# A change to a kernel

A Trainium2 kernel in Tile. Each change is traced through the code before it is run; then its result is given, and at the end why.

## The inputs

From the reference program:

~~~python
D_MODEL = 1024
BATCH = 1
SEQ = 512
DEPTH = 2
DEC_BATCH = 8
DEC_SEQ = 1
PAST_LEN = 1024
PAGE_SIZE = 128
N_EVEN = (DEPTH + 1) // 2
N_ODD = DEPTH // 2
EPS = 1e-6
W_A = D_MODEL
CONV_W = 3
H_B = 16
HD_B = 64
W_B = H_B * HD_B
DIL_PATTERNS = ((128, 1), (512, 4), (2048, 16))
MAX_WINDOW = 2048
POOL_SIZES = (2, 4, 8, 16)
N_POOL = 4
W_C = D_MODEL
G_C = W_C // N_POOL
POOL_MAX = 16
H_D = 4
DK_D = 256
DV_D = 256
W_D = H_D * DV_D
RET_CHUNK = 128
kernel_name = 'hybrid_conv_dilattn_pool_retention_step'
_drawn_inputs = setup_inputs
def setup_inputs(seed: int = 0) -> dict:
    key = jax.random.key(seed)
    keys = jax.random.split(key, 32)
    cnt = [0]
    def nrm(shape, s):
        kk = keys[cnt[0]]
        cnt[0] += 1
        return jax.random.normal(kk, shape, jnp.float32) * s
    d = D_MODEL
    wb = min(MAX_WINDOW, PAST_LEN)
    in_e = 4 * W_A + 4 * W_B
    in_o = 2 * W_C + 2 * H_D * DK_D + 2 * W_D
    return {
        'x_prompt': nrm((BATCH, SEQ, d), 1.0),
        'x_sample': nrm((DEC_BATCH, DEC_SEQ, d), 1.0),
        'c_prompt': nrm((BATCH, d), 1.0),
        'c_sample': nrm((DEC_BATCH, d), 1.0),
        'state_conv': nrm((N_EVEN, DEC_BATCH, CONV_W - 1, W_A), 1.0),
        'cache_win_k': nrm((N_EVEN, DEC_BATCH, wb, H_B, HD_B), 1.0),
        'cache_win_v': nrm((N_EVEN, DEC_BATCH, wb, H_B, HD_B), 1.0),
        'state_pool': nrm((N_ODD, DEC_BATCH, POOL_MAX - 1, W_C), 1.0),
        'state_ret': nrm((N_ODD, DEC_BATCH, H_D, DK_D, DV_D), 0.1),
        'norm_e': 1.0 + nrm((N_EVEN, d), 0.02),
        'ada_w_e': nrm((N_EVEN, d, 3 * d), 0.3 * d ** -0.5),
        'ada_b_e': nrm((N_EVEN, 3 * d), 0.02),
        'w_in_e': nrm((N_EVEN, d, in_e), d ** -0.5),
        'conv_w': nrm((N_EVEN, CONV_W, W_A), CONV_W ** -0.5),
        'conv_b': nrm((N_EVEN, W_A), 0.02),
        'w_out_e': nrm((N_EVEN, W_A + W_B, d), (W_A + W_B) ** -0.5),
        'norm_o': 1.0 + nrm((N_ODD, d), 0.02),
        'ada_w_o': nrm((N_ODD, d, 3 * d), 0.3 * d ** -0.5),
        'ada_b_o': nrm((N_ODD, 3 * d), 0.02),
        'w_in_o': nrm((N_ODD, d, in_o), d ** -0.5),
        'pool_w': nrm((N_ODD, N_POOL, G_C, G_C), G_C ** -0.5),
        'pool_scale': 1.0 + nrm((N_ODD, W_C), 0.1),
        'w_out_o': nrm((N_ODD, W_C + W_D, d), (W_C + W_D) ** -0.5),
        'norm_f': 1.0 + nrm((d,), 0.02),
    }
def setup_inputs(seed=0):
    import zlib
    import numpy as np
    out = dict(_drawn_inputs(seed))
    spreads = {}
    factors = {'cache_win_k': 3.881,
     'cache_win_v': 2.883,
     'conv_b': 27.84,
     'pool_scale': 7.287,
     'norm_f': 8.485}
    for name, (base, spread) in spreads.items():
        noise = np.random.default_rng([zlib.crc32(name.encode()), seed]).standard_normal(out[name].shape)
        drawn = base * np.exp(spread * noise) if base else spread * noise
        out[name] = __import__('jax').numpy.asarray(drawn.astype(out[name].dtype))
    for name, factor in factors.items():
        out[name] = (out[name] * factor).astype(out[name].dtype)
    return out
~~~

## The kernel

This version passes the check below. Parts that the changes do not touch are left out, as marked.

~~~python
import heapq
from collections import deque
from contextlib import ExitStack
import numpy as np
import concourse.bass as bass
import concourse.tile as tile
from concourse import mybir
from concourse._compat import with_exitstack
F32 = mybir.dt.float32
F32R = mybir.dt.float32r
ACTF = mybir.ActivationFunctionType
ALU = mybir.AluOpType
AX = mybir.AxisListType
PSUM = bass.MemoryType.PSUM
P = 128
D = 1024
KT = D // P
S = 512
NB = 8
T = S + NB
H0 = 256
EPS = 1e-6
NEG = 1e30
H_B = 16
H_D = 4
C_ID = 0
C_BD = 128
C_KDEC = 385
C_RC = 401
C_BCL = 465
C_BCR = 593
C_MV = 657
C_SV = 665
C_S8 = 669
C_W = 677
# ... lines 36 to 38 left out
    def logc(d, longest):
        c = ((d >= 0) & (d <= 128)).astype(np.float64)
        c += (d >= 0) & (d % 4 == 0) & (d <= 512)
        c += (d >= 0) & (d % 16 == 0) & (d <= longest)
        return np.where(c > 0, np.log(np.maximum(c, 1.0)), -NEG)
    p = np.arange(P)
    d = p[:, None] + 384 - np.arange(S)[None, :]
    bias = slopes[:, None, None] * d[None] - logc(d, 2048)[None]
    bias = np.where(logc(d, 2048)[None] <= -NEG, NEG, bias)
    small = np.zeros((P, C_W))
    small[:, C_ID:C_ID + P] = np.eye(P)
    b_, h_ = p // H_B, p % H_B
    half, row = (p // 32) % 2, p % 32
    jj, bb = np.arange(64) // NB, np.arange(64) % NB
    small[:, C_BCL:C_BCL + P] = (h_[:, None] % 2) == (p[None, :] // 64)
    small[:, C_BCR:C_BCR + 64] = (b_[:, None] == bb[None, :]) & (h_[:, None] // 2 == jj[None, :])
    small[:, C_MV:C_MV + 8] = row[:, None] == 8 * half[:, None] + np.arange(8)[None, :]
    small[:, C_SV:C_SV + 4] = (p // 32)[:, None] == np.arange(4)[None, :]
    small[:, C_S8:C_S8 + 8] = (p[:, None] == 32 * (np.arange(8) % 4)[None, :] + np.arange(8)[None, :])
    dd = np.concatenate([128 - p, 512 - 4 * np.arange(96), 1024 - 16 * np.arange(32), [0]])
    small[:, C_BD:C_BD + 257] = -slopes[p % H_B][:, None] * dd[None] + logc(dd, 1024)[None]
    for h in range(H_D):
        for jb in range(4):
            small[:, C_KDEC + 4 * h + jb] = np.exp((S - 1.0 - (jb * P + p)) * log_g[h])
    for g, w in enumerate((2, 4, 8, 16)):
        small[:, C_RC + 16 * g:C_RC + 16 * g + 16] = 1.0 / np.minimum(w, np.arange(16) + 1.0)[None]
    e = np.arange(640)[None, :] - 128 - p[:, None]
    dec = np.where(e >= 0, np.exp(np.maximum(e, 0)[None] * log_g[:, None, None]), 0.0)
    return {
        "c_bias": bias.astype(np.float32),
        "c_small": small.astype(np.float32),
        "c_dec": dec.astype(np.float32),
    }
@with_exitstack
def hybrid_kernel(ctx: ExitStack, tc: tile.TileContext, a, o):
    nc = tc.nc
    H1A, H1B, DV, DK = 10, 2, 9, 10
    n_made = [0]
    def mk(pool, shape, dt, tag, bufs=None):
        n_made[0] += 1
        return pool.tile(shape, dt, name=f"{tag}_{n_made[0]}", tag=tag, bufs=bufs)
    cp = ctx.enter_context(tc.tile_pool(name="cp", bufs=1))
    tp = ctx.enter_context(tc.tile_pool(name="tp", bufs=52))
    vp = ctx.enter_context(tc.tile_pool(name="vp", bufs=4))
    wp = ctx.enter_context(tc.tile_pool(name="wp", bufs=4))
    bp = ctx.enter_context(tc.tile_pool(name="bp", bufs=3))
    mmp = ctx.enter_context(tc.tile_pool(name="mmp", bufs=2, space=PSUM))
    auxp = ctx.enter_context(tc.tile_pool(name="auxp", bufs=4, space=PSUM))
    dram = ctx.enter_context(tc.tile_pool(name="dr", bufs=1, space=bass.MemoryType.DRAM))
    def tt(n=T, dt=F32, p=P):
        n_made[0] += 1
        return tp.tile([p, 530], dt, name=f"t_{n_made[0]}", tag="t")[:, 0:n]
    def tr(n=T):
        return tt(n, F32R)
    def t4(p=P, dt=F32):
        n_made[0] += 1
        return vp.tile([p, D], dt, name=f"v_{n_made[0]}", tag="v")
    def big():
        return mk(bp, [P, 2048], F32, "big")
    def mm2():
        return mk(mmp, [P, 2, 512], F32, "mm")
    def aux(shape):
        return mk(auxp, shape, F32, "aux")
    def p2(t):
        return t[:, 0:S].rearrange("p (a b) -> p a b", a=2)
    def p4(t):
        return t[:, 0:S].rearrange("p (a b) -> p a b", a=4)
    def flat(t):
        return t.rearrange("p a b -> p (a b)")
    def act(out, in_, func=ACTF.Copy, bias=None, scale=1.0, accum_out=None):
        kw = {}
        if bias is not None:
            kw["bias"] = bias
        if accum_out is not None:
            kw["accum_out"] = accum_out
        return nc.scalar.activation(out=out, in_=in_, func=func, scale=scale, **kw)
    def vcopy(out, in_):
        return nc.vector.tensor_copy(out, in_)
    def vtt(out, in0, in1, op):
        return nc.vector.tensor_tensor(out=out, in0=in0, in1=in1, op=op)
    def stt(out, in0, scalar, in1, op0, op1):
        return nc.vector.scalar_tensor_tensor(out=out, in0=in0, scalar=scalar, in1=in1, op0=op0, op1=op1)
    def vts(out, in0, s1, s2, op0, op1=None):
        if op1 is None:
            return nc.vector.tensor_scalar(out=out, in0=in0, scalar1=s1, scalar2=None, op0=op0)
        return nc.vector.tensor_scalar(out=out, in0=in0, scalar1=s1, scalar2=s2, op0=op0, op1=op1)
    def load(out, in_):
        return nc.sync.dma_start(out=out, in_=in_)
    def mm(out, lhsT, rhs, start, stop):
        nc.tensor.matmul(out, lhsT=lhsT, rhs=rhs, start=start, stop=stop)
    def f(x):
        return x.bitcast(F32)
    def lo_of(lo, x, hi):
        vtt(lo, x, f(hi), ALU.subtract)
    def hilo(x, n=T):
        hi, lo = tr(n), tr(n)
        act(hi, x)
        lo_of(lo, x, hi)
        return hi, lo
    def hilo_later(dt, x, n=T):
        hi, lo = tr(n), tr(n)
        act(hi, x)
        at(dt, lo_of, lo, x, hi)
        return hi, lo
    now, seqn = [0], [0]
    timed, side, fill, aside = [], [], deque(), deque()
    def at(dt, fn, *args):
        seqn[0] += 1
        heapq.heappush(timed, (now[0] + dt, seqn[0], fn, args))
    def put(fn, *args, after=0):
        seqn[0] += 1
        heapq.heappush(side, (now[0] + after, seqn[0], fn, args))
    def put_fill(fn, *args, after=0):
        fill.append((now[0] + after, fn, args))
    def put2(fn, *args):
        aside.append((fn, args))
    def tick():
        now[0] += 1
        while timed and timed[0][0] <= now[0]:
            _, _, fn, args = heapq.heappop(timed)
            fn(*args)
        if side and side[0][0] <= now[0]:
            _, _, fn, args = heapq.heappop(side)
            fn(*args)
        elif fill and fill[0][0] <= now[0]:
            _, fn, args = fill.popleft()
            fn(*args)
        if aside and now[0] % 2 == 0:
            fn, args = aside.popleft()
            fn(*args)
    def drain():
        while timed or side or fill or aside:
            tick()
    csm = cp.tile([P, C_W], F32, name="csm")
    ident = csm[:, C_ID:C_ID + P]
    zer = cp.tile([P, P], F32, name="zer")
    eps = cp.tile([P, 1], F32, name="eps")
    on_d = cp.tile([P, P], F32, name="on_d")
    pv = cp.tile([P, 104], F32, name="pv")
    scT = cp.tile([P, KT, 32], F32, name="scT")
    mA = [cp.tile([P, KT, 9], F32, name=f"mA{i}") for i in range(2)]
    mS = [cp.tile([P, KT, 10], F32, name=f"mS{i}") for i in range(2)]
    mG = [cp.tile([P, KT, 9], F32, name=f"mG{i}") for i in range(2)]
    bsc = [cp.tile([P, KT], F32, name=f"bsc{i}") for i in range(2)]
    zs = [cp.tile([P, 64, NB], F32, name="zs0"), cp.tile([P, 48, NB], F32, name="zs1")]
    sgs = [cp.tile([P, 16, NB], F32, name=f"sgs{i}") for i in range(2)]
# ... lines 185 to 189 left out
    PV = {"norm0": 0, "ada0": 8, "cw": 32, "cb": 56, "norm1": 64, "ada1": 72, "ps": 96}
    def pvc(name, j):
        return pv[:, PV[name] + j:PV[name] + j + 1]
# ... lines 193 to 210 left out
    def w_raw():
        i = n_raw[0]
        if i < len(seq):
            n_raw[0] += 1
            it = seq[i]
            r = mk(wp, [P, KT, P], F32, "wraw", 4)
            load(r, w_in[it[1]][it[2]] if it[0] == "z" else w_out[it[1]][it[2], it[3]])
            raws.append(r)
    def w_hi():
        if n_split[0] < len(seq):
            n_split[0] += 1
            r = raws.popleft()
            hi = mk(wp, [P, KT, P], F32R, "whi", 3)
            act(hi, r)
            split.append([hi, None, r, []])
    def w_lo(parts=(0, 1)):
        if split and len(split[-1][3]) < 2:
            hi, _, r, done = split[-1]
            if split[-1][1] is None:
                split[-1][1] = mk(wp, [P, KT, P], F32R, "wlo", 3)
            for i in parts:
                c = slice(4 * i, 4 * i + 4)
                lo_of(split[-1][1][:, c], r[:, c], hi[:, c])
                done.append(i)
    def take_w(expect):
        assert seq[cur[0]] == expect, (seq[cur[0]], expect)
        cur[0] += 1
        return split.popleft()
    def mm3(ps, w, k, hh, hl, first, last, halves=(0, 1), end=T):
        hi, lo = w[0][:, k, :], w[1][:, k, :]
        for n, (wt, rhs) in enumerate(((hi, hh), (hi, hl), (lo, hh))):
            st, sp = first and n == 0, last and n == 2
            if 0 in halves:
                mm(ps[:, 0, 0:H0], wt, rhs[:, 0:H0], st, sp)
            if 1 in halves:
                mm(ps[:, 1, 0:end - H0], wt, rhs[:, H0:end], st, sp)
    def advance(k):
        if k == 1 or (k == 5 and n_split[0] < cur[0] + 2):
            w_hi()
        if k in (3, 6):
            w_lo((0,))
        if k in (4, 7):
            w_lo((1,))
        if k in (5, 7) and n_raw[0] < n_split[0] + 4:
            w_raw()
    def product(expect, ps, hs, first=True, last=True, end=T):
        w = take_w(expect)
        for k in range(KT):
            mm3(ps, w, k, hs[k][0], hs[k][1], first and k == 0, last and k == KT - 1, end=end)
            advance(k)
            tick()
    def sample_z(layer, m, ps):
        vcopy(zs[layer][:, m, :], ps[:, 1, H0:H0 + NB])
    def z_tile(layer, m, h, end=T):
        ps = mm2()
        product(("z", layer, m), ps, h, end=end)
        return ps
    def ada_load(layer, kind, j):
        raw = big().rearrange("p (k s c) -> p k s c", k=KT, s=2)
        load(raw, a["ada_" + "eo"[layer]][j if kind == "ss" else KT + j])
        return raw
    def ada_mm(raw):
        ps = aux([P, 2, P])
        for k in range(KT):
            g = 32 * (k % 4)
            mm(ps[g:g + 32], scT[:, k, :], raw[:, k], k < 4, k >= 4)
        md = mk(cp, [P, 2, P], F32, "md", 2)
        act(md, ps)
        return md
    def ada_fin(layer, kind, j, md):
# ... lines 281 to 287 left out
        if kind == "ss":
            vts(mS[layer][:, j, 0:9], m[:, 0, :], pvc(f"ada{layer}", j), None, ALU.add)
            vts(mA[layer][:, j, :], m[:, 1, :], bsc[layer][:, j:j + 1], pvc(f"norm{layer}", j), ALU.add, ALU.mult)
        else:
            for s in range(2):
                vts(mG[layer][:, 2 * j + s, :], m[:, s, :], pvc(f"ada{layer}", 16 + 2 * j + s), None, ALU.add)
    def ada_two(layer, kind, j, raws):
        ps = aux([P, 4, P])
        for c, raw in enumerate(raws):
            for k in range(KT):
                g = 32 * (k % 4)
                mm(ps[g:g + 32, 2 * c:2 * c + 2], scT[:, k, :], raw[:, k], k < 4, k >= 4)
        md = tt(4 * P).rearrange("p (s c) -> p s c", s=4)
        act(md, ps)
        put_fill(ada_two_fin, layer, kind, j, md, after=2)
    def ada_two_fin(layer, kind, j, md):
        pt = aux([P, 4, P])
# ... lines 305 to 310 left out
        def cols(t, c, n):
            return t[:, c:c + n].unsqueeze(2).to_broadcast([P, n, 9])
# ... lines 313 to 320 left out
    def h_full(layer, j, xp, xs):
        x = tt()
        vtt(x[:, S:T], xs, mA[layer][:, j, 0:NB], ALU.mult)
        vtt(x[:, S:T], x[:, S:T], mS[layer][:, j, 0:NB], ALU.add)
        act(x[:, 0:S], xp, ACTF.Identity, scale=mA[layer][:, j, 8:9], bias=mS[layer][:, j, 8:9])
        return x
    def rms_sums(parts, n=T):
        blocks = [c * P for c in range(n // P)] + ([n - P] if n % P else [])
        pc = aux([P, len(blocks)])
        for i, c in enumerate(blocks):
            for k, sq in enumerate(parts):
                mm(pc[:, i:i + 1], sq[:, c:c + P], on_d[:, 0:1], k == 0, k == len(parts) - 1)
        return pc
    def rms_roots(pc, scale=1.0):
        rc = mk(cp, [P, 5], F32, "rc", 2)[:, 0:pc.shape[1]]
        act(rc, pc, ACTF.Sqrt, bias=eps[:, 0:1], scale=scale)
        nc.vector.reciprocal(rc, rc)
        return rc
    def rms_rows(rc, r):
        pr, n = aux([P, S]), r.shape[1]
        for i in range(4):
            mm(pr[:, i * P:(i + 1) * P], rc[:, i:i + 1].to_broadcast([P, P]), ident, True, True)
        act(r[:, 0:S], pr)
        if n > S:
            pr = aux([P, n - S])
            mm(pr, rc[:, 4:5].to_broadcast([P, P]), ident[:, P - n + S:P], True, True)
            vcopy(r[:, S:n], pr)
    warm = cp.tile([P, 1], F32, name="warm")
# ... lines 349 to 364 left out
    for layer in range(2):
        o0 = PV[f"ada{layer}"] + 8
        vts(bsc[layer], pv[:, o0:o0 + 8], 1.0, None, ALU.add)
    def keep_warm(x, n):
        ps = aux([P, H0])
        for _ in range(n):
            mm(ps, ident, x[:, 0:H0], True, True)
# ... lines 372 to 387 left out
    def first_two(k):
        if not w01:
            w01.extend((take_w(seq[0]), take_w(seq[1])))
        for w, ps in zip(w01, ps01):
            mm3(ps, w, k, h0[k][0], h0[k][1], k == 0, k == KT - 1)
# ... lines 393 to 418 left out
    QL = (0, 128, 256, 256)
    ada_w = {}
    scores = tt(256).rearrange("p (t b h) -> p t b h", t=2, b=NB)
    qdr = dram.tile([KT, NB, P], F32, name="qdr")
    Q0 = 5
    v_next = []
    def head_pair(p):
        st = {}
        def v_out(vf):
            pt = aux([P, 4, P])
            for i in range(4):
                nc.tensor.transpose(pt[:, i, :], vf[:, i * P:(i + 1) * P], ident)
            return lambda: v_rows(pt)
        def v_rows(pt):
            vtm = tt(S)
            act(vtm, flat(pt))
            at(1, load, wv[:, :, p * P:(p + 1) * P], p4(vtm))
            vhl = t4(dt=F32R).rearrange("p (a e l d) -> p a e l d", a=4, e=2, l=2)
            vte = vtm.rearrange("p (a e d) -> p a e d", a=4, e=2)
            act(vhl[:, :, :, 0, :], vte)
            at(2 if p == 0 else 7, lo_of, vhl[:, :, :, 1, :], vte, vhl[:, :, :, 0, :])
            st["v"] = vhl
        def k_split(kf):
            kh, kl = tr(S), tr(S)
            act(kh, kf)
            at(2, lo_of, kl, kf, kh)
            st["k"] = (kh, kl)
        def q_rows():
            pq = aux([NB, P])
            nc.tensor.transpose(pq, zs[0][:, 32 + p, :], ident)
            qt = tt(P, p=NB)
            act(qt, pq)
            at(1, load, qdr[p], qt)
            at(4, q_load)
        def window_load():
            kw = big().rearrange("p (t b d) -> p t b d", t=2, b=NB)
            c = a["cache_win_k"][0].rearrange("b s h d -> s b (h d)")[:, :, p * P:(p + 1) * P]
            load(kw[:, 0], c[896:1024])
            load(kw[0:96, 1], c[512:896].rearrange("(n s) b d -> n s b d", s=4)[:, 0])
            load(kw[96:128, 1], c[0:512].rearrange("(n s) b d -> n s b d", s=16)[:, 0])
            st["kw"] = kw
            ada_w[p] = ada_load(1, "ss", p)
            if p % 2:
                at(20 if p < KT - 1 else 28, put_fill, ada_two, 1, "ss", p - 1, (ada_w[p - 1], ada_w[p]))
        def q_load():
            st["qb"] = t4().rearrange("p (b d) -> p b d", b=NB)
            load(st["qb"], qdr[p].partition_broadcast(P))
            for t in range(2):
                at(11 + 4 * t, put2, window_scores, t, st["kw"])
        def score(blocks):
            if blocks[0] == 0:
# ... lines 470 to 474 left out
            for qb in blocks:
                N = max(H0, (qb + 1) * P)
# ... lines 477 to 483 left out
            for qb in blocks:
                for e in range(2):
                    soft(e, qb, out[e, qb])
        def soft(e, qb, s):
            if qb == 0:
                st["mn", e], st["ls", e] = mk(cp, [P, 4], F32, "mn", 4), mk(cp, [P, 4], F32, "ls", 4)
# ... lines 490 to 493 left out
            nc.vector.tensor_tensor_reduce(
                out=sb, in0=s[:, 0:n], in1=bt[e][:, S - n:S], scale=1.0, scalar=3e38, op0=ALU.add, op1=ALU.min,
                accum_out=mn,
            )
# ... lines 498 to 500 left out
        def norm(e, qb):
            ls, sb = st["ls", e][:, qb:qb + 1], st["E", e][qb]
            nc.vector.reciprocal(ls, ls)
            if qb % 2:
                act(sb, sb, ACTF.Copy, scale=ls)
            else:
                vts(sb, sb, ls, None, ALU.mult)
        groups = (((0, 0), (1, 0), (2, 0), (3, 0)), ((1, 1), (2, 1), (3, 1)), ((3, 3), (2, 2), (3, 2)))
        def turns(g):
            n = len(groups[g]) * P
            eps_ = [aux([P, S]) for _ in range(2)]
            for e in range(2):
                for c, blk in enumerate(groups[g]):
                    nc.tensor.transpose(
                        eps_[e][:, c * P:(c + 1) * P], st["E", e][blk[0]][:, blk[1] * P:(blk[1] + 1) * P], ident
                    )
            later = v_next.pop()() if g == 0 and v_next else None
            for e in range(2):
                ep = eps_[e]
# ... lines 520 to 527 left out
        def weigh(e, jb):
# ... lines 529 to 532 left out
            for m in range(2):
                mm(
                    st["ov", e][:, q0:S], st["v"][:, jb, e].rearrange("p a d -> p (a d)"),
                    st["T", e, g][m][:, c0:c0 + S - q0], jb == 0 and m == 0, jb == 3 and m == 1,
                )
            if jb == 3:
# ... lines 539 to 547 left out
        def window_scores(t, kw):
            vtt(kw[:, t], kw[:, t], st["qb"], ALU.mult)
            at(1, window_sums, t, kw)
        def window_sums(t, kw):
            nc.vector.tensor_reduce(
                out=scores[:, t, :, 2 * p:2 * p + 2], in_=kw[:, t].rearrange("p b (h d) -> p b h d", d=64),
                op=ALU.add, axis=AX.X,
            )
        vps = ps01[0] if p == 0 else z_tile(0, 48 + p, h0)
        vf = tt(S)
        act(p2(vf), vps[:, :, 0:H0])
        sample_z(0, 48 + p, vps)
        if p:
            v_next.append(lambda: v_out(vf))
        else:
            put_fill(lambda: v_out(vf)(), after=2)
        kps = ps01[1] if p == 0 else z_tile(0, 40 + p, h0)
        kf = tt(S)
        act(p2(kf), kps[:, :, 0:H0])
        sample_z(0, 40 + p, kps)
        at(1, load, o["k_t"][p], kf)
        at(3, k_split, kf)
        gps = z_tile(0, 56 + p, h0)
        sg = tt(S)
        act(p2(sg), gps[:, :, 0:H0], ACTF.Silu)
        sample_z(0, 56 + p, gps)
        st["sg"] = sg
        bt = [tt(S) for _ in range(2)]
        for e in range(2):
            load(bt[e], a["c_bias"][2 * p + e])
        at(5, window_load)
        qps = z_tile(0, 32 + p, h0)
        qh, ql = tr(S), tr(S)
        st["q"] = (qh, ql)
        act(p2(qh), qps[:, :, 0:H0], ACTF.Copy, scale=-0.125)
        def q_lo():
            stt(p2(ql), qps[:, :, 0:H0], -0.125, p2(f(qh)), ALU.mult, ALU.subtract)
            sample_z(0, 32 + p, qps)
        at(1, q_lo)
        for blocks, n in (((0, 1), 0), ((2, 3), 4)):
            put(score, blocks, after=Q0 + n)
        for g, n in enumerate((11, 13, 16)):
            put(turns, g, after=Q0 + n)
        for e, ticks in ((0, (18, 19, 20, 21)), (1, (22, 23, 24, 26))):
            for i, n in enumerate(ticks):
                put(weigh, e, i, after=Q0 + n)
    T2 = [(tr(S), tr(S)) for _ in range(2)]
    for x in T2[0] + T2[1]:
        nc.gpsimd.memset(f(x[:, 0:P]), 0.0)
    scv = cp.tile([P, KT, NB, 2], F32, name="scv")
    for p in range(KT):
        if p == 6:
            load(scv, a["conv_t"])
        head_pair(p)
    uc = mk(cp, [P, KT, 15 + NB], F32, "uc", 1)[:, :, 0:2 + 2 * NB]
    csl = cp.tile([P, KT, NB], F32, name="csl")
    ysb = cp.tile([P, KT, NB], F32, name="ysb")
    ynw = cp.tile([P, KT, NB], F32, name="ynw")
    pT = cp.tile([P, 2, P + 16], F32, name="pT")
    nc.gpsimd.memset(pT, 0.0)
    yhl = [None] * (2 * KT)
    soft = {}
    def soft_scores():
        prod = tt(P).rearrange("p (b k e) -> p b k e", b=NB, k=KT)
        nc.gpsimd.memset(prod, 0.0)
        for e in range(2):
            r = slice(64 * e, 64 * e + 64)
            vtt(prod[r, :, :, e].rearrange("p b k -> p k b"), zs[0][r, 32:40, :], zs[0][r, 40:48, :], ALU.mult)
        st = aux([P, 257])
        for t in range(2):
            nc.tensor.transpose(st[:, t * P:(t + 1) * P], scores[:, t].rearrange("p b h -> p (b h)"), ident)
        mm(st[:, 256:257], prod.rearrange("p b k e -> p (b k e)"), on_d[:, 0:1], True, True)
        bd = csm[:, C_BD:C_BD + 257]
        sc = tt(257)
        stt(sc[:, 0:256], st[:, 0:256], 0.125, bd[:, 0:256], ALU.mult, ALU.add)
        stt(sc[:, 256:257], st[:, 256:257], 128.0, bd[:, 256:257], ALU.mult, ALU.add)
        sm = mk(cp, [P, 2], F32, "sm", 1)
        nc.vector.tensor_reduce(out=sm[:, 0:1], in_=sc, op=ALU.max, axis=AX.X, negate=True)
        act(sc, sc, ACTF.Exp, bias=sm[:, 0:1], accum_out=sm[:, 1:2])
        nc.vector.reciprocal(sm[:, 1:2], sm[:, 1:2])
        vts(sc, sc, sm[:, 1:2], None, ALU.mult)
        soft["sc"] = sc
        put(soft_turn, after=4)
    def soft_turn():
        sc = soft["sc"]
        pt_ = aux([P, 2, P])
        for t in range(2):
            nc.tensor.transpose(pt_[:, t, :], sc[:, t * P:(t + 1) * P], ident)
        vcopy(pT[:, :, 0:P], pt_)
        pnr = mk(cp, [P, 64], F32, "pnr", 1)
        vts(pnr, csm[:, C_BCR:C_BCR + 64], sc[:, 256:257], None, ALU.mult)
        soft["pnr"] = pnr
        put(soft_new, after=2)
    def soft_new():
        pnb = aux([P, 64])
        mm(pnb, csm[:, C_BCL:C_BCL + P], soft["pnr"], True, True)
        vtt(ynw, pnb.rearrange("p (k b) -> p k b", b=NB), zs[0][:, 48:56, :], ALU.mult)
    windows = {}
    def window_load(bb):
        vw = big().rearrange("p (t d) -> p t d", t=2)
        c = a["cache_win_v"][0, bb].rearrange("s h d -> s (h d)")
        load(vw[:, 0, :], c[896:1024])
        load(vw[0:96, 1, :], c[512:896].rearrange("(n s) d -> n s d", s=4)[:, 0, :])
        load(vw[96:128, 1, :], c[0:512].rearrange("(n s) d -> n s d", s=16)[:, 0, :])
        windows[bb] = vw
    def window_weigh(b0):
        pd = aux([P, 512])
        for t in range(2):
            for u in range(2):
                for half in range(2):
                    g = 32 * (2 * u + half)
                    mm(
                        pd[g:g + 32, :], pT[:, t, (b0 + u) * H_B:(b0 + u) * H_B + 32],
                        windows[b0 + u][:, t, half * 512:(half + 1) * 512], t == 0, t == 1,
                    )
        mdg = ada_mm(ada_g.pop(b0 // 2))
        put_fill(ada_fin, 0, "g", b0 // 2, mdg, after=2)
        om = tt(512).rearrange("p (h d) -> p h d", d=64)
        vtt(
            om, pd.rearrange("p (h d) -> p h d", d=64),
            csm[:, C_MV:C_MV + 8].unsqueeze(2).to_broadcast([P, 8, 64]), ALU.mult,
        )
        put(window_gather, b0, om, after=4)
    def window_gather(b0, om):
        yb = aux([P, 4, 4])
        for i in range(4):
            mm(
                yb[:, i, :], om[:, 2 * i:2 * i + 2, :].rearrange("p h d -> p (h d)"),
                csm[:, C_SV:C_SV + 4], True, True,
            )
        vcopy(
            ysb[:, :, b0:b0 + 2].rearrange("p (h i) u -> p i u h", h=2), yb.rearrange("p i (u h) -> p i u h", u=2)
        )
    def split_yB(j):
        if j == 0:
            vtt(ysb, ysb, ynw, ALU.add)
            act(sgs[0][:, 8:16, :], zs[0][:, 56:64, :], ACTF.Silu)
        vtt(yB[j][:, S:T], ysb[:, j, :], sgs[0][:, 8 + j, :], ALU.mult)
        yhl[j] = hilo(yB[j])
    hooks = {}
    def hook(i, fn, *args):
        hooks.setdefault(i, []).append((fn, args))
    hook(5, put, soft_scores)
    for b0 in range(0, NB, 2):
        i = 5 + 3 * b0 - (2 if b0 else 0)
        hook(i, window_load, b0)
        hook(i, window_load, b0 + 1)
        hook(i, lambda j=b0 // 2: ada_g.__setitem__(j, ada_load(0, "g", j)))
        hook(8 + 3 * b0, put, window_weigh, b0)
    ada_g = {}
    hook(12, load, o["kv_t"], zs[0][:, 40:56, :].rearrange("p (a k) b -> p a k b", a=2))
    hook(16, lambda: vcopy(uc[:, :, 2::2], scv[:, :, :, 1]))
    for j in range(KT):
        hook(27 + j // 2, put2, split_yB, j)
    def a_tile(i, m):
        for fn, args in hooks.pop(i, ()):
            fn(*args)
        return z_tile(0, m, h0)
    xT = [None] * KT
    def res(m):
        xT[m] = tt()
        load(xT[m], a["x_t"][:, m, :])
    hook(31, res, 0)
    for t in range(KT):
        cps = a_tile(4 * t, 8 + t)
        cg = tt(S)
        act(p2(cg), cps[:, :, 0:H0])
        sample_z(0, 8 + t, cps)
        xps = a_tile(4 * t + 1, 16 + t)
        ue = tt(S + 2)
        nc.gpsimd.memset(ue[:, 0:2], 0.0)
        vtt(ue[:, 2:S + 2].rearrange("p (a b) -> p a b", a=2), xps[:, :, 0:H0], p2(cg), ALU.mult)
        sample_z(0, 16 + t, xps)
        vcopy(uc[:, t, 0:2], ue[:, S:S + 2])
        us = uc[:, t, 3::2]
        vtt(us, zs[0][:, 8 + t, :], zs[0][:, 16 + t, :], ALU.mult)
        cv = tt(S)
        def conv(t=t, ue=ue, cv=cv, us=us):
            vts(cv, ue[:, 2:S + 2], pvc("cw", 16 + t), pvc("cb", t), ALU.mult, ALU.add)
            stt(cv, ue[:, 1:S + 1], pvc("cw", 8 + t), cv, ALU.mult, ALU.add)
            stt(cv, ue[:, 0:S], pvc("cw", t), cv, ALU.mult, ALU.add)
            vts(csl[:, t, :], us, pvc("cw", 16 + t), pvc("cb", t), ALU.mult, ALU.add)
            stt(csl[:, t, :], scv[:, t, :, 1], pvc("cw", 8 + t), csl[:, t, :], ALU.mult, ALU.add)
            stt(csl[:, t, :], scv[:, t, :, 0], pvc("cw", t), csl[:, t, :], ALU.mult, ALU.add)
        at(2, conv)
# ... lines 733 to 742 left out
        def split_yA(t=t):
            yhl[KT + t] = hilo(yA[t])
# ... lines 745 to 748 left out
    def out_tile(layer, m, ps, halves=(0, 1)):
        product(("o", layer, 1, m), ps, yhl[0:KT], True, False)
        product(("o", layer, 0, m), ps, yhl[KT:], False, True)
    def gated(layer, m, ps, x):
        g = mG[layer]
        tmp = mk(cp, [P, NB], F32, "gtmp", 2)
        vtt(tmp, ps[:, 1, H0:H0 + NB], g[:, m, 0:NB], ALU.mult)
        vtt(x[:, S:T], tmp, x[:, S:T], ALU.add)
        stt(p2(x), ps[:, :, 0:H0], g[:, m, 8:9], p2(x), ALU.mult, ALU.add)
    at(8, load, o["conv_t"], uc)
    xsp1 = dram.tile([P, KT, T], F32, name="xsp1")
    xa = [None] * KT
    sqa = tt()
    def scaled(j, out=None):
        x = xT[j] if out is None else out
        vtt(x[:, S:T], xT[j][:, S:T], mA[1][:, j, 0:NB], ALU.mult)
        act(x[:, 0:S], xT[j][:, 0:S], ACTF.Copy, scale=mA[1][:, j, 8:9])
        xT[j] = x
    def scaled_split(j):
        hi, lo = tr(T + 10), tr(T + 10)
        act(hi[:, 0:T], xT[j])
        act(hi[:, T:T + 10], mS[1][:, j, :])
        lo_of(lo[:, 0:T], xT[j], hi[:, 0:T])
        lo_of(lo[:, T:T + 10], mS[1][:, j, :], hi[:, T:T + 10])
        xa[j] = (hi, lo)
    for m in range(KT):
        ps = mm2()
        if m < KT - 1:
            at(4, res, m + 1)
        if m in (0, 2):
            at(14, put_fill, ada_two, 1, "g", m, [ada_load(1, "g", m + i) for i in range(2)])
        if m == KT - 1:
            act(warm, eps, ACTF.Sqrt)
        out_tile(0, m, ps)
        gated(0, m, ps, xT[m])
        sq = sqa if m == 0 else tt()
        act(sq, xT[m], ACTF.Square)
        if m > 0:
            vtt(sqa, sqa, sq, ALU.add)
        if m < KT - 1:
            at(2, load, xsp1[:, m, :], xT[m])
            d = 6 if m < 5 else 20 if m == 5 else 8
            at(d, scaled, m)
            at(d + 2, scaled_split, m)
    load(xsp1[:, m, :], xT[m])
    scaled(m, tt())
    scaled_split(m)
    h1, r1 = [[tr(), tr()] for _ in range(KT)], tt()
    def r1_sums():
        at(1, r1_roots, rms_sums([sqa]))
    def r1_roots(pc):
        at(1, rms_rows, rms_roots(pc), r1)
    def h1_scale(j):
        vtt(xT[j], xT[j], r1, ALU.mult)
    def h1_x(j):
        x = xT[j]
        vtt(x[:, S:T], x[:, S:T], mS[1][:, j, 0:NB], ALU.add)
        act(x[:, 0:S], x[:, 0:S], ACTF.Identity, bias=mS[1][:, j, 8:9])
        act(h1[j][0], x)
        at(2, lo_of, h1[j][1], x, h1[j][0])
    at(3, r1_sums)
    for j in range(KT):
        at(H1A - 2 + H1B * j, h1_scale, j)
        at(H1A + H1B * j, h1_x, j)
    def z_first(m, scale=1.0):
        ps = z_tile(1, m, xa, T + 10)
        vf, ws = tt(S), mk(cp, [P, 9], F32, "ws", 2)
        stt(p2(vf), ps[:, :, 0:H0], scale, p2(r1), ALU.mult, ALU.mult)
        vcopy(ws, ps[:, 1, T - H0:T - H0 + 9])
        vtt(zs[1][:, m, :], ps[:, 1, H0:H0 + NB], r1[:, S:T], ALU.mult)
        vtt(zs[1][:, m, :], zs[1][:, m, :], ws[:, 0:NB], ALU.add)
        if scale != 1.0:
            vts(ws, ws, scale, None, ALU.mult)
        act(vf, vf, ACTF.Identity, bias=ws[:, 8:9])
        return vf
    G = [1.0 - 2.0 ** (-5.0 - h) for h in range(H_D)]
    vdr = dram.tile([H_D, NB, 2 * P], F32, name="vdr")
    qd = tt(512).rearrange("p (k b r) -> p k b r", k=2, b=NB)
    nc.gpsimd.memset(qd, 0.0)
    qdv = qd.rearrange("p k b r -> p k (b r)")[:, :, 0:33 * 7 + 1:33]
    yhl = [None] * (2 * KT)
    def ret_head(h):
        st = {"of": [], "sq": []}
        yD = [None, None]
        def v_turn(i, vf):
            pt = aux([P, 4, P])
            for jb in range(4):
                nc.tensor.transpose(pt[:, jb, :], vf[:, jb * P:(jb + 1) * P], ident)
            act(st["vh"][:, :, i, :], pt)
            lo_of(st["vl"][:, :, i, :], pt, st["vh"][:, :, i, :])
        def k_turn(i, kf):
            pt = aux([P, 4, P])
            for jb in range(4):
                nc.tensor.transpose(pt[:, jb, :], kf[:, jb * P:(jb + 1) * P], ident)
            kd = tt(S)
            vtt(p4(kd), pt, csm[:, C_KDEC + 4 * h:C_KDEC + 4 * h + 4].unsqueeze(2).to_broadcast([P, 4, P]), ALU.mult)
            st["kd", i] = [p4(x) for x in hilo(kd, S)]
        def k_split(i, kf):
            kh, kl = tr(S), tr(S)
            vcopy(kh, kf)
            lo_of(kl, kf, kh)
            st["k", i] = (kh, kl)
        def state(i, part):
            if i == 0 and part == 0:
                st["S"] = aux([P, 2, 256])
            c = 6 * part
            for jb in range(2 * part, 2 * part + 2):
                kh, kl = st["kd", i]
                for kk, vv in ((kh, st["vh"]), (kh, st["vl"]), (kl, st["vh"])):
                    mm(st["S"][:, i, :], kk[:, jb, :], vv[:, jb].rearrange("p a b -> p (a b)"), c == 0, c == 11)
                    c += 1
            if i == 1 and part == 1:
                so = tt(S)
                act(so, flat(st["S"]))
# ... lines 863 to 876 left out
        def weigh(i, part):
# ... lines 878 to 880 left out
            for jb in range(2 * part, 2 * part + 2):
                q0 = QL[jb]
                for c, (vv, e) in enumerate((("vh", 0), ("vh", 1), ("vl", 0))):
                    mm(ov[:, q0:S], st[vv][:, jb, i, :], st["E", jb][e], jb == 0 and c == 0, jb == 3 and c == 2)
            if part == 1:
                y, sq = tt(), tt(S)
# ... lines 887 to 892 left out
        def norm():
            ms = aux([P, S])
            mm(ms, on_d, st["sq"][0], True, True)
            rr = tt(S)
            act(rr, ms, ACTF.Sqrt, bias=eps[:, 0:1], scale=4.0)
            act(st["orr"], st["om"], ACTF.Sqrt, bias=eps[:, 0:1], scale=4.0)
            st["rr"] = rr
            at(1, inv, 0)
            at(4, inv, 1)
            for i in range(2):
                at(7 + 3 * i, gate, i)
        def inv(half):
            c = slice(half * 256, half * 256 + 256)
            nc.vector.reciprocal(st["rr"][:, c], st["rr"][:, c])
            if half:
                nc.vector.reciprocal(st["orr"], st["orr"])
        def gate(i):
            y = yD[i]
            vtt(y[:, 0:S], y[:, 0:S], st["rr"], ALU.mult)
            vtt(y[:, 0:S], y[:, 0:S], st["sg"][i][:, 0:S], ALU.mult)
            vtt(y[:, S:T], st["oS"][:, i, :], st["orr"], ALU.mult)
            vtt(y[:, S:T], y[:, S:T], st["sg"][i][:, S:T], ALU.mult)
            at(7, fin, i)
        def fin(i):
            yhl[2 * h + i] = hilo(yD[i])
        def v_rows():
            pq = aux([NB, 2, P])
            for i in range(2):
                nc.tensor.transpose(pq[:, i, :], zs[1][:, 32 + 2 * h + i, :], ident)
            vt = tt(2 * P, p=NB)
            act(vt, flat(pq))
            at(1, load, vdr[h], vt)
            at(4, v_cast)
        def v_cast():
            for b0 in range(0, NB, 4):
                vb = t4().rearrange("p (b v) -> p b v", b=4)
                load(vb, vdr[h, b0:b0 + 4].partition_broadcast(P))
                st["vb", b0] = vb
        def state_load(b0):
            sb = big().rearrange("p (b k v) -> p b k v", b=4, k=2)
            src = a["state_ret"][0, b0:b0 + 4, h].rearrange("b (k p) v -> p b k v", p=P)
            for k in range(2):
                load(sb[:, :, k, :], src[:, :, k, :])
            st["sb", b0] = sb
        def state_new(b0, i):
            sb, vb = st["sb", b0], st["vb", b0]
            act(sb[:, i], sb[:, i], ACTF.Copy, scale=G[h])
            for k in range(2):
                stt(sb[:, i, k, :], vb[:, i, :], st["ksc"][:, k, b0 + i:b0 + i + 1], sb[:, i, k, :], ALU.mult, ALU.add)
            if i == 3:
                at(3, state_store, b0)
        def state_store(b0):
            dst = o["new_ret_sample"][0, b0:b0 + 4, h].rearrange("b (k p) v -> p b k v", p=P)
            for k in range(2):
                load(dst[:, :, k, :], st["sb", b0][:, :, k, :])
        def state_read():
            po = aux([P, 256])
            for b0 in (0, 4):
                for k in range(2):
                    for i in range(4):
                        mm(
                            po[32 * i:32 * i + 32, :], qd[:, k, b0 + i, :], st["sb", b0][:, i, k, :],
                            b0 == 0 and k == 0, b0 > 0 and k == 1,
                        )
            st["pos"] = tt(256)
            act(st["pos"], po)
            put(sample_out, after=4)
        def sample_out():
            pot = aux([P, 2, NB])
            for i in range(2):
                mm(pot[:, i, :], st["pos"][:, i * P:(i + 1) * P], csm[:, C_S8:C_S8 + NB], True, True)
            oS, oq = mk(cp, [P, 2, NB], F32, "oS", 2), mk(cp, [P, 2, NB], F32, "oq", 2)
            vcopy(oS, pot)
            vtt(oq, oS, oS, ALU.mult)
            vtt(oq[:, 0, :], oq[:, 0, :], oq[:, 1, :], ALU.add)
            st["oS"], st["oq"] = oS, oq
            put(sample_ms, after=3)
        def sample_ms():
            st["om"] = aux([P, NB])
            mm(st["om"], on_d, st["oq"][:, 0, :], True, True)
            st["orr"] = mk(cp, [P, NB], F32, "orr", 2)
            put(norm, after=1)
        st["vh"] = t4(dt=F32R).rearrange("p (a i d) -> p a i d", a=4, i=2)
        st["vl"] = t4(dt=F32R).rearrange("p (a i d) -> p a i d", a=4, i=2)
        for i in range(2):
            if h == 0:
                vf = z_first(32 + i)
            else:
                ps = z_tile(1, 32 + 2 * h + i, h1)
                vf = tt(S)
                act(p2(vf), ps[:, :, 0:H0])
                sample_z(1, 32 + 2 * h + i, ps)
            put(v_turn, i, vf, after=DV if h == 0 else 2)
        put(v_rows, after=DV if h == 0 else 2)
        for i in range(2):
            if i == 1:
                state_load(0)
            if h == 0:
                kf = z_first(24 + i, 1.0 / 16.0)
            else:
                ps = z_tile(1, 24 + 2 * h + i, h1)
                kf = tt(S)
                act(p2(kf), ps[:, :, 0:H0], ACTF.Copy, scale=1.0 / 16.0)
                sample_z(1, 24 + 2 * h + i, ps)
            at(1, k_split, i, kf)
            put(k_turn, i, kf, after=DK if h == 0 else 2)
        st["ksc"] = mk(cp, [P, 2, NB], F32, "ksc", 2)
        vts(st["ksc"], zs[1][:, 24 + 2 * h:26 + 2 * h, :], 1.0 / 16.0, None, ALU.mult)
        for i in range(2):
            for part in range(2):
                put(state, i, part, after=5 + (DK if h == 0 else 0))
        for i in range(4):
            put2(state_new, 0, i)
        for i in range(2):
            if i == 0:
                state_load(4)
                st["dec"], st["dec3"] = tt(S), tt(256)
                load(st["dec"], a["c_dec"][h, :, P:P + S])
                load(st["dec3"], a["c_dec"][h, :, 0:256])
            ps = z_tile(1, 16 + 2 * h + i, h1)
            qh, ql = tr(S), tr(S)
            act(p2(qh), ps[:, :, 0:H0])
            lo_of(p2(ql), ps[:, :, 0:H0], p2(qh))
            sample_z(1, 16 + 2 * h + i, ps)
            st["q", i] = (qh, ql)
        vcopy(qdv, zs[1][:, 16 + 2 * h:18 + 2 * h, :])
        for i in range(4):
            put2(state_new, 4, i)
        for jb in range(4):
            put(score, jb, after=3)
        st["sg"] = []
        for i in range(2):
            ps = z_tile(1, 40 + 2 * h + i, h1)
            sg = tt()
            act(p2(sg), ps[:, :, 0:H0], ACTF.Silu)
            act(sg[:, S:T], ps[:, 1, H0:H0 + NB], ACTF.Silu)
            st["sg"].append(sg)
            if i == 0:
                put(weigh, 0, 0)
                put(weigh, 0, 1)
                put(state_read)
                put(weigh, 1, 0)
                put(weigh, 1, 1)
    for h in range(H_D):
        ret_head(h)
    spl = t4()[:, 0:KT * NB * 15].rearrange("p (k b w) -> p k b w", k=KT, b=NB)
    load(spl, a["pool_t"])
    uc1 = mk(cp, [P, KT, 15 + NB], F32, "uc", 1)
    def pool_group(g):
        w = (2, 4, 8, 16)[g]
        st = {}
        def means(i, ue):
            vcopy(uc1[:, 2 * g + i, 0:15], ue[:, S + 1:S + 16])
            sw, lo, step = ue, 0, 1
            while step < w:
# ... lines 1048 to 1062 left out
        def mix(i, ct):
# ... lines 1064 to 1066 left out
            for n, (x, y) in enumerate(((0, 0), (0, 1), (1, 0))):
                lt = st["w"][x][:, ct * 256 + i * P:ct * 256 + (i + 1) * P]
                rh = st["p", ct][y]
                mm(mp[0][:, 0:H0], lt, rh[:, 0:H0], ct == 0 and n == 0, ct == 1 and n == 2)
                mm(mp[1][:, 0:T - H0], lt, rh[:, H0:T], ct == 0 and n == 0, ct == 1 and n == 2)
            if ct == 1:
                e = 2 * g + i
# ... lines 1074 to 1077 left out
        def fin(e, y):
            yhl[KT + e] = hilo(y)
        def weights():
            pwr = tt(S)
            load(pwr.rearrange("p (c e) -> p c e", c=2), a["pool_w"][0, g].rearrange("(c p) e -> p c e", p=P))
            def cut():
                st["w"] = hilo(pwr, S)
            at(6, cut)
# ... lines 1086 to 1092 left out
            at(2, means, i, ue)
        st["sg"] = []
        for i in range(2):
            ps = z_tile(1, 8 + 2 * g + i, h1)
            s_ = tt()
            act(p2(s_), ps[:, :, 0:H0], ACTF.Silu)
            act(s_[:, S:T], ps[:, 1, H0:H0 + NB], ACTF.Silu)
            st["sg"].append(s_)
            put(mix, i, 0, after=5)
            put(mix, i, 1, after=5)
    for g in range(4):
        pool_group(g)
    load(o["pool_keep"], a["state_pool"][0, :, 1:15, :])
    xo = [[tt(512) for _ in range(2)] for _ in range(4)]
    xos = [tt(512, p=NB) for _ in range(2)]
    nf = [tt(512) for _ in range(2)]
    for half in range(2):
        load(nf[half], a["norm_f"][half * 512:(half + 1) * 512].partition_broadcast(P))
    rs = cp.tile([P, 5], F32, name="rs")
    ss = cp.tile([P, 5, KT], F32, name="ss")
    nc.gpsimd.memset(ss, 0.0)
    def pool_rows():
        vcopy(uc1[:, :, 15:15 + NB], zs[1][:, 0:8, :])
        load(o["pool_t"], uc1)
    at(6, pool_rows)
    def rows(m, blocks):
        hf, c = m // 4, (m % 4) * P
        sq = tt(P)
        for i in blocks:
            n = P if i < 4 else NB
            px = aux([n, P])
            nc.tensor.transpose(px, xT[m][:, i * P:i * P + n], ident)
            act(sq[0:n], px, ACTF.Square, scale=1.0 / 32.0, accum_out=ss[0:n, i, m:m + 1])
            dst = xo[i] if i < 4 else xos
            vtt(dst[hf][:, c:c + P], px, nf[hf][0:n, c:c + P], ALU.mult)
    def rows_scale(blocks):
        i0, i1 = blocks[0], blocks[-1] + 1
        nc.vector.tensor_reduce(out=rs[:, i0:i1], in_=ss[:, i0:i1], op=ALU.add, axis=AX.X)
        act(rs[:, i0:i1], rs[:, i0:i1], ACTF.Sqrt, bias=eps[:, 0:1])
        nc.vector.reciprocal(rs[:, i0:i1], rs[:, i0:i1])
        for i in blocks:
            if i < 4:
                act(xo[i][0], xo[i][0], ACTF.Copy, scale=rs[:, i:i + 1])
                vts(xo[i][1], xo[i][1], rs[:, i:i + 1], None, ALU.mult)
                for hf in range(2):
                    q = nc.scalar if i == 1 else nc.sync
                    q.dma_start(out=o["y_prompt"][0, i * P:(i + 1) * P, hf * 512:(hf + 1) * 512], in_=xo[i][hf])
            else:
                for hf in range(2):
                    vts(xos[hf], xos[hf], rs[0:NB, i:i + 1], None, ALU.mult)
                    load(o["y_sample"].rearrange("b s d -> (b s) d")[:, hf * 512:(hf + 1) * 512], xos[hf])
    def res1(m):
        xT[m] = tt()
        load(xT[m], xsp1[:, m, :])
    res1(0)
    for m in range(KT - 1):
        ps = mm2()
        at(6, res1, m + 1)
        out_tile(1, m, ps)
        gated(1, m, ps, xT[m])
        for n, b in ((2, range(3)), (4, range(3, 5))):
            at(n if m < KT - 2 else n + 2, rows, m, b)
    m = KT - 1
    act(warm, eps, ACTF.Sqrt)
    ws = []
    for hf in (1, 0):
        ps = mm2()
        for half in (1, 0):
            if hf == 1:
                ws.append((take_w(("o", 1, half, m)), yhl[0:KT] if half else yhl[KT:]))
            w, hs = ws[1 - half]
            for k in range(KT):
                mm3(ps, w, k, hs[k][0], hs[k][1], half == 1 and k == 0, half == 0 and k == KT - 1, (hf,))
                if hf == 1:
                    advance(k)
                tick()
        x, g, c = xT[m], mG[1], slice(256 * hf, 256 * hf + 256)
        stt(x[:, c], ps[:, hf, 0:H0], g[:, m, 8:9], x[:, c], ALU.mult, ALU.add)
        if hf == 1:
            tmp = mk(cp, [P, NB], F32, "gtmp", 2)
            vtt(tmp, ps[:, 1, H0:H0 + NB], g[:, m, 0:NB], ALU.mult)
            vtt(x[:, S:T], tmp, x[:, S:T], ALU.add)
        blocks = range(2) if hf == 0 else range(2, 5)
        at(4, rows, m, blocks)
        at(6, rows_scale, blocks)
    drain()
def layout(i):
    def tiles(w):
        k, c = w.shape
        return w.reshape(k // D, KT, P, c // P, P).transpose(0, 3, 2, 1, 4)
    def ada(w):
        w = w.reshape(KT, P, 3, KT, P)
        ss = w[:, :, 0:2].transpose(3, 1, 0, 2, 4)
        g = w[:, :, 2].reshape(KT, P, 4, 2, P).transpose(2, 1, 0, 3, 4)
        return np.concatenate([ss, g])
    def features(x):
        return x.reshape(x.shape[:-1] + (KT, P)).transpose((x.ndim, x.ndim - 1) + tuple(range(x.ndim - 1)))
# ... lines 1190 to 1201 left out
_OUTS = {
    "y_prompt": (1, 512, 1024), "y_sample": (8, 1, 1024), "conv_t": (P, KT, 2 + 2 * NB), "k_t": (KT, P, S),
    "new_win_v_prompt": (1, 1, 512, 16, 64), "kv_t": (P, 2, KT, NB), "pool_t": (P, KT, 15 + NB),
    "pool_keep": (8, 14, 1024), "new_ret_prompt": (1, 1, 4, 256, 256), "new_ret_sample": (1, 8, 4, 256, 256),
}
def results(r):
    conv = r["conv_t"].transpose(2, 1, 0).reshape(2 + 2 * NB, D)
    pool = r["pool_t"].transpose(2, 1, 0).reshape(15 + NB, D)
    kv = r["kv_t"].transpose(1, 3, 2, 0).reshape(2, 1, NB, 1, H_B, D // H_B)
    return (
        r["y_prompt"], r["y_sample"], conv[None, None, 0:2], conv[2:].reshape(1, NB, 2, D),
        r["k_t"].reshape(D, S).T.reshape(1, 1, S, H_B, D // H_B), kv[0], r["new_win_v_prompt"], kv[1],
        pool[None, None, 0:15], np.concatenate([r["pool_keep"], pool[15:, None]], axis=1)[None],
        r["new_ret_prompt"], r["new_ret_sample"],
    )
def kernel(**inputs):
# ... lines 1218 to 1223 left out
    for name, v in given.items():
        arrays[f"in_{name}"] = v = np.ascontiguousarray(v)
        ins[name] = nc.dram_tensor(f"in_{name}", v.shape, mybir.dt.from_np(v.dtype), kind="ExternalInput").ap()
    for name, shape in _OUTS.items():
        outs[name] = nc.dram_tensor(f"out_{name}", shape, F32, kind="ExternalOutput").ap()
# ... lines 1229 to 1235 left out
~~~

## The check

Each version is built for the chip and then run in the instruction-level simulator with its race detector on. The run must end, and the outputs must be finite and agree with the reference within bounds. A version can fail by a data race, a semaphore race, a deadlock, NaN or inf, wrong values, a read of memory that it has not written, or a refusal by the build. The simulator fills memory that was never written with NaN and refuses most reads of bytes that still belong to an earlier tile. Tile gives a tile its slot at its first write; tiles of one tag take their slots in the order in which the code first writes them, while other ready work may be reordered; a deadlock over slots is found when the kernel is built.

## Change 1, to the kernel above

~~~diff
--- before.py
+++ after.py
@@ -78,7 +78,7 @@
         n_made[0] += 1
         return pool.tile(shape, dt, name=f"{tag}_{n_made[0]}", tag=tag, bufs=bufs)
     cp = ctx.enter_context(tc.tile_pool(name="cp", bufs=1))
-    tp = ctx.enter_context(tc.tile_pool(name="tp", bufs=52))
+    tp = ctx.enter_context(tc.tile_pool(name="tp", bufs=46))
     vp = ctx.enter_context(tc.tile_pool(name="vp", bufs=4))
     wp = ctx.enter_context(tc.tile_pool(name="wp", bufs=4))
     bp = ctx.enter_context(tc.tile_pool(name="bp", bufs=3))
~~~

### Trace

1. The diff has one hunk. `tp = ... bufs=52` becomes `bufs=46`. It touches the SBUF pool `tp`, whose single tag "t" serves every `tt()` and `tr()` tile as [p, 530] fp32. No shape, index, PSUM bank or semaphore line changes. The pool shrinks, so space is no concern.

2. The rule to test: tiles of tag "t" get slots in the order of their first writes, and a slot returns only after the last access to its tile. A blocked first write is harmless if ready work elsewhere can free a slot. It is fatal if every release depends on that write or on a later one. The question at each peak is therefore which readers can still run.

3. Attention, head pair 7. `h0` holds 16 tiles, `yB[0..6]` 7, `T2` 4 and `scores` 1, which makes 28. Around `score((2,3))` come kh, kl, qh, ql (4), bt (2), sg (1), E (8) and the conv phase's `cg` (1): 44. The q and k tiles retire on matmuls that precede the last E writes. This fits, as far as the printed part of `score` and `soft` shows.

4. End of the conv phase, t = 7. `h0` (16) lives until z product 31. `mm2()` has 2 buffers, so product 31 needs product 29's PSUM, which the write of `ue` and `sample_z` free. Before that `ue`: `yhl[0..5]` 12 tiles, `yB[6..7]` 2, `yhl[8..14]` at most 14, `cg` 1, so 16+12+2+14+1 = 45, and `ue` is the 46th. It just fits. A blocked lo in `split_yB(6)` then waits for products 30 and 31, which free `h0`. Lines 733 to 742 are left out, so this holds only for the printed tiles.

5. Layer 0 output. `yhl` is 32 tiles, `xT[0..5]` 6, `sqa` 1 and `xa[0..2]` 6: 45. `xa[3]` hi is the 46th and its lo blocks. Does that stop the kernel? Product m = 7 needs the PSUM of m = 5, freed by `gated(0, 5, ...)`, which writes `xT[5]`, already loaded at tick 4 of m = 4. The matmuls of m = 6 and m = 7 need no new "t" tile, so they run and release `yhl`. In code order this phase would reach 52, but here it stalls and resumes.

6. Start of layer 1. `xa` 16 and `h1` 16, with `xT` retiring one by one as `h1_x` runs, plus r1, qd, kf, kh, kl: about 38. It closes.

7. Retention, h = 3. `h1` 16, `yhl[0..5]` 12, qd 1, k 4, q 4, dec 2: 39. E for jb 0 to 2 adds 6, giving 45; the last score's matmuls then free k and q. `score` is left out in part, but nothing printed overruns.

8. Pool phase, g = 3. Retention leaves `yhl[0..7]`, from `yhl[2 * h + i] = hilo(yD[i])`: 16 tiles, read only by the layer 1 output products. `h1` keeps 16 until the last z product, `z_tile(1, 8 + 2 * g + i, h1)` with i = 1. `fin(e, y)` sets `yhl[KT + e] = hilo(y)`: groups 0 and 1 leave 8 tiles. Group 2's `put(mix, 1, ..., after=5)` runs around ticks 5 and 6 of group 3's first product, so e = 4 and e = 5 hold 4 tiles, or 3 with one `y` still unsplit. Subtotal: 43 or 44.

9. Group 3's own tiles before its second `ue`. `st["w"] = hilo(pwr, S)` is 2 tiles. `at(2, means, i, ue)` for i = 0 falls two ticks into the second product, and `mix` indexes `st["p", ct][y]` with y 0 and 1, so ct = 0 holds a pair, 2 tiles. That gives 47 or 48 before the second `ue`, itself one more. The call of `weights` and most of `means` are left out; `at(6, cut)` and the `mix` reads show the tiles, not every tick.

10. Can anything release a slot there? `h1` needs z product 4 of the group. With two `mm` buffers, product 4 needs product 2's PSUM, which is evacuated into that second `ue`, behind the blocked tile. `yhl` needs the output products, whose other half needs this group's `yhl[14]` and `yhl[15]`. `st["w"]` and `st["p", 0]` are read again by `mix` for i = 1, which needs the sg of product 4. Every holder waits on a later write: a cycle. With 52 slots the 48 or 49 tiles fit.

11. Weighing: the phases of steps 3 to 7 stall or squeeze through. Step 8's set with step 9's tiles exceeds 46 with no reordering that frees a slot. The remaining doubt is the unseen timing in `pool_group`. The forecast is a deadlock over "t" slots, found at build; no data hazard comes before it, since Tile orders slot reuse.

Verdict before the run: it deadlocks (chance of passing: 13 in 100).

### Result

The version deadlocked.

~~~text
DeadlockException: Deadlock detected!
Tile t_989_6834 (needed by I-6837, InstTensorTensor from kernel.py::118) is waiting for a slot of tag 't' of pool 'tp' (bufs=46); all of that tag's slots are held by t_699_4190, t_700_4191, t_732_4477, t_733_4478, t_765_4775, t_766_4776, t_798_5073, t_799_5074, t_821_5325, t_822_5326, t_854_5622, t_855_5623, t_879_5858, t_880_5859, t_882_5877, t_883_5878, t_888_5921, t_889_5922, t_891_5934, t_892_5935, t_894_5953, t_895_5954, t_900_6003, t_901_6004, t_903_6022, t_904_6023, t_910_6082, t_911_6083, t_913_6101, t_914_6102, t_916_6134, t_923_6199, t_927_6211, t_928_6212, t_931_6237, t_944_6384, t_ [cut]
Tile wraw_992_6880 (needed by I-6881, InstDMACopy from kernel.py::126) is waiting for a slot of tag 'wraw' of pool 'wp' (bufs=4); all of that tag's slots are held by wraw_964_6595, wraw_975_6688, wraw_980_6751, wraw_987_6817.
If the tiles on a line above must be live at the same time, raise bufs= for their tag or give some of them another tag.
  line 1229, in kernel: with tile.TileContext(nc) as tc:
~~~

## Why change 1 failed

Another version passed the same check. Against the failing version (the hunks that bear on the fault; 8 others are left out):

~~~diff
--- before.py
+++ after.py
@@ -78,7 +78,7 @@
         n_made[0] += 1
         return pool.tile(shape, dt, name=f"{tag}_{n_made[0]}", tag=tag, bufs=bufs)
     cp = ctx.enter_context(tc.tile_pool(name="cp", bufs=1))
-    tp = ctx.enter_context(tc.tile_pool(name="tp", bufs=46))
+    tp = ctx.enter_context(tc.tile_pool(name="tp", bufs=52))
     vp = ctx.enter_context(tc.tile_pool(name="vp", bufs=4))
     wp = ctx.enter_context(tc.tile_pool(name="wp", bufs=4))
     bp = ctx.enter_context(tc.tile_pool(name="bp", bufs=3))
~~~

The change cuts pool `tp` from 52 slots to 46. The stop falls in the layer 0 output loop. `h1` was made as 16 consecutive tiles; the printed holders show no such run, and only 10 of the 46 names are cut, so the phases that hold `h1` are excluded; the count below fits layer 0's output loop.

The count is exact: 16 `yhl` pairs (32), `xT[0..5]` (6), `sqa` (1), `xa[0..2]` (6) and the `hi` of `xa[3]` (1) make 46. The waiting tile is very likely its `lo`, first written by `lo_of(lo[:, 0:T], xT[j], hi[:, 0:T])`, which matches `InstTensorTensor`.

`yhl` is released only by the product of m = 7, and `xT` and `xa` live on into layer 1. That product needs further weight tiles. `wraw_992` waits for one of four raws, whose last reader is `lo_of` in `w_lo`, Vector work written after the blocked one. Likely the Vector stream held there, so the weight splits, the matmuls and the releases never came. The message shows both waits, not this link.

The rule, from the check and the message: live tiles of one tag may not exceed `bufs` when each release depends on a later write. `bufs=52` cures it.

On a chip. The build stops while the instructions are being ordered, so no program exists and nothing reaches a chip.

The trace in hindsight. The outcome was reached by a wrong cause: the trace put the cycle in the pool phase, but the build stopped at layer 0's output.

Step 5 held the decisive count, 45 and then `lo` blocked, which recounts correctly. Its conclusion is false: "so they run and release `yhl`". The matmuls need no "t" tile, but they need weight splits, and `wraw_992` was stuck. Step 11's "phases of steps 3 to 7 stall or squeeze through" is false for the same reason.

Steps 8 to 10 concern a phase never reached with 46 slots, and rested partly on left-out lines; not run. The result settles step 4: the conv phase was passed.

To carry over. When a pool's `bufs` is cut in a kernel whose engines issue in the written order, as under `tc.manual_schedule()`, do not excuse a blocked first write because the matmuls that would free slots use other tags: follow their operands back to work on the blocked engine, here the weight residuals on Vector.
